# Modulated transformer block: windowed attention, pooled mixing, gates and layer norm

A Trainium2 kernel in Tile, and a series of changes to it. Each change is traced through the code, then its result is given.

The kernel multiplies a 2048 by 1024 activation by its weights in quads: each quad combines half-blocks of weights and activations into seven products (`B11`, `T1`, `T2`, `B21`, `T3`, `B22`, `T4`) that accumulate in PSUM banks `q.a`, `q.b` and `q.c`. Every operand of these products is split into a high and a low `F32R` part, and `mm3` issues three matmuls per slice on `pe`. `head` computes the shift and scale columns of `mod`, prepares the activation sets in SBUF and already runs the first products of the opening pair of quads. `run` then walks the list of products one tick at a time, with `at` and `defer` placing splits, casts, stores and weight folding between them. Tracked accesses to tiles order the engines, and tags with a fixed `bufs` count bound how many tiles live at once.

## The inputs

The reference program's inputs, by name, type and shape:

~~~text
x: float32 [1, 2048, 1024]
c: float32 [1, 1024]
rel_bias: float32 [32, 16]
w_ada: float32 [1, 1024, 3072]
b_ada: float32 [1, 3072]
w_in: float32 [1, 1024, 6400]
sinks: float32 [1, 16]
w_pool_mix: float32 [1, 4, 256, 256]
pool_scale: float32 [1, 1024]
w_attn_proj: float32 [1, 1024, 1024]
w_pool_proj: float32 [1, 1024, 1024]
w_out: float32 [1, 1024, 1024]
ln_gain: float32 [1, 1024]
ln_bias: float32 [1, 1024]
~~~

## The kernel

This version passes the check below. Parts that the changes do not touch are left out, as marked.

~~~python
import math
from contextlib import ExitStack
from itertools import cycle
import numpy as np
import concourse.bass as bass
import concourse.tile as tile
from concourse import mybir
from concourse.masks import make_identity
from concourse._compat import with_exitstack
F32 = mybir.dt.float32
F32R = mybir.dt.float32r
AF = mybir.ActivationFunctionType
ALU = mybir.AluOpType
PSUM = bass.MemoryType.PSUM
DRAM = bass.MemoryType.DRAM
P = 128
D = 1024
S = 2048
KT = D // P
CH = 512
NCH = S // CH
NB = CH // P
HEADS = 16
HD = 64
WIN = 128
BUCKETS = 32
MAX_DIST = 128
BIG = 1.0e30
ALPHA = 2.0 ** 0.25
EPS = 1e-5
POOL_W = (2, 4, 8, 16)
ET = 384
TQ, TK, TV, TAG, TPG, TMA, TMP = 0, 8, 9, 10, 18, 26, 34
# ... lines 34 to 42 left out
    def __init__(self, tc, engine):
        self.tc, self.engine = tc, engine
# ... lines 45 to 70 left out
):
    nc = tc.nc
    pe, act, dve, pool, sp = (Ordered(tc, e) for e in (nc.tensor, nc.scalar, nc.vector, nc.gpsimd, nc.sync))
    dp = ctx.enter_context(tc.tile_pool(name="dp", bufs=1, space=DRAM))
    cp = ctx.enter_context(tc.tile_pool(name="cp", bufs=1))
    ps = ctx.enter_context(tc.tile_pool(name="ps", bufs=1, space=PSUM))
    wp = ctx.enter_context(tc.tile_pool(name="wp", bufs=1))
    BF16 = mybir.dt.bfloat16
    set_names = ("B11", "T1", "T2", "B21", "T3", "B22", "T4")
    def set_tile(n):
        return cp.tile([P, 4, 2, CH], F32R, tag=f"set_{n}", name=f"set_{n}")
    sets = {n: set_tile(n) for n in ("B11", "T1", "B21")}
    ident = cp.tile([P, P], F32, name="ident")
    mod = cp.tile([P, 24], F32, name="mod")
    nsink = cp.tile([P, HEADS], F32, name="nsink")
    psc = cp.tile([P, KT], F32, name="psc")
    mhalf = cp.tile([P, 1], F32, name="mhalf")
    warm = cp.tile([P, 1], F32, name="warm")
    wmix_d = dp.tile([KT, P, KT, P], F32, name="wmix_d")
    e_d = dp.tile([HEADS, ET], F32, name="e_d")
    e_rep = dp.tile([P, HEADS, ET], F32, name="e_rep")
    gate_d = dp.tile([KT, P], F32, name="gate_d")
    SUM_ORDER = ("B11", "B21", "B22", "T3", "T1", "T4", "T2")
    POOL_ORDER = ("B11", "T1", "B21", "B22", "T3", "T2", "T4")
    class SetStore:
        def __init__(self, name, order=SUM_ORDER):
            self.t = dp.tile([7, 4, P, CH], F32, name=name)
            self.slot = {n: i for i, n in enumerate(order)}
        def put(self, name, i, src):
            sp.dma_start(self.t[self.slot[name], i], src)
# ... lines 101 to 103 left out
        def half(self, name, h):
            return self.t[self.slot[name], 2 * h : 2 * h + 2].rearrange("i p c -> p i c")
# ... lines 106 to 108 left out
    gates_d = {n: dp.tile([2, KT, 2, P, CH], F32, name=f"{n}_d") for n in ("ag", "pg", "ma", "mp")}
    q_d = dp.tile([2, KT, 2, 2, P, CH], F32, name="q_d")
    k_d = dp.tile([2, P, 2, D], F32, name="k_d")
    v_d = dp.tile([2, P, 2, 2 * NB, P], F32, name="v_d")
    px_d = dp.tile([KT, P, S], F32, name="px_d")
    pw_d = dp.tile([KT, P, S], F32, name="pw_d")
    sums_d = dp.tile([36, P, 2, CH], F32, name="sums_d")
    y_d = dp.tile([S // P, P, KT, P], F32, name="y_d")
    def cols(t, n):
        return t[:, n * CH : (n + 1) * CH]
    def cols2(t, n):
        return t[:, n * D : (n + 1) * D]
    def as32(ap):
        return ap.bitcast(F32)
    def low(engine, dst, src, hi):
        engine.tensor_tensor(dst, src, as32(hi), ALU.subtract)
    def mm(*args, **kw):
        pe.matmul(*args, **kw)
    def mm3(acc, whi, wlo, uhi, ulo, start, stop, **kw):
        mm(acc, whi, uhi, start=start, stop=False, **kw)
        mm(acc, whi, ulo, start=False, stop=False, **kw)
        mm(acc, wlo, uhi, start=False, stop=stop, **kw)
    def bank(tag="mm"):
        if tag in ("c1", "pv"):
            return phase_ps["now"].tile([P, CH], F32, tag=tag, bufs=phase_ps["pv"] if tag == "pv" else 1, name=tag)
        return ps.tile([P, CH], F32, tag=tag, bufs=4 if tag == "mm" else 1, name=tag)
    phase_ps = {}
    class Pools:
# ... lines 137 to 139 left out
        def __enter__(self):
            self.stack = ExitStack()
            self.t = self.stack.enter_context(tc.tile_pool(name=self.name, bufs=1, reuse_waits="tile"))
            phase_ps["now"] = self.stack.enter_context(
                tc.tile_pool(name=self.name + "_ps", bufs=1, space=PSUM, reuse_waits="tile")
# ... lines 145 to 147 left out
        def __exit__(self, *e):
            self.stack.close()
        def weights(self):
            return wp.tile([P, 4, CH], F32, tag="W", bufs=2, name="W")
        def last(self, own):
            return (self.t if own else wp).tile([P, CH], F32, tag="A22", bufs=2, name="A22")
        def split(self, extra):
            if extra:
                return self.t.tile([P, D], F32R, tag="wx", bufs=self.bufs["wx"], name="w_set")
            return wp.tile([P, D], F32R, tag="wset", bufs=4, name="w_set")
        def turn_of(self, ring):
            return next(self.turns[ring]) if ring in self.turns else None
        def spare(self, dt=F32):
            room = self.turn_of("spare")
            if room is not None:
                return room
            return self.t.tile([P, D], dt, tag="spare", bufs=self.bufs["spare"], name="spare")
        def pair(self):
            t = self.t.tile([P, D], F32, tag="spare", bufs=self.bufs["spare"], name="spare")
            return [x.bitcast(F32R) for x in by_halves(t)]
        def two_halves(self):
            if "v" in self.turns:
                return next(self.turns["v"])()
            return self.t.tile([P, D], F32, tag="spare", bufs=self.bufs["spare"], name="spare").bitcast(F32R)
        def own(self, name="x", dt=F32, tag="x"):
            return self.t.tile([P, CH], dt, tag=tag, bufs=self.bufs[tag], name=name)
        def c(self, name="c", dt=F32):
            return self.own(name, dt, "c")
        def scratch(self):
            return self.t.tile([P, D], BF16, tag="scratch", bufs=1, name="scratch")
        def p(self, name):
            return self.own(name, F32, "p")
# ... lines 180 to 184 left out
    def by_halves(t):
        return cols(t, 0), cols(t, 1)
    class Quad:
        def __init__(self, srcs, consume, sums=None, again=False):
            self.srcs, self.consume, self.sums, self.again = srcs, consume, sums, again
            self.at, self.parts, self.rings, self.opened, self.prefetch = {}, {}, {}, False, None
            self.summed = False
        def load_w(self, ph, q=sp, a12=True):
# ... lines 193 to 199 left out
            else:
                q.dma_start(x[:, 0, :], self.srcs[0][:, 0:CH])
        def load_last(self, ph, own, q=sp):
            self.a22 = ph.last(own)
            q.dma_start(self.a22, self.srcs[1][:, CH:])
        def sum1(self, e=pool):
            e.tensor_tensor(self.w[:, 1, :], self.w[:, 2, :], self.a22, ALU.add)
# ... lines 207 to 211 left out
        def keep_sum(self, n):
            if self.sums is not None and not self.again:
                sp.dma_start(self.sums[:, n, :], self.w[:, 1 + n, :])
        def late(self, e=pool):
            x = self.w
            e.tensor_tensor(x[:, 3, :], x[:, 3, :], x[:, 1, :], ALU.subtract)
        def first(self):
            return self.w[:, 0:2]
        def second(self):
            return self.w[:, 1::2]
        def third(self):
            return self.w[:, 2:4]
    def halves(hi, lo):
        return [(hi[:, x * CH : (x + 1) * CH], lo[:, x * CH : (x + 1) * CH]) for x in range(2)]
    def by_two(t):
        return t.rearrange("p (a c) -> p a c", a=2)
    def pair_split(ph, raw):
# ... lines 229 to 231 left out
        return halves(hi, lo)
    def product(acc, w, name, first=False, i0=0, i1=4, beat=None):
        t = sets[name]
        hi, lo = w
        for i in range(i0, i1):
            cols = slice(i * P, (i + 1) * P)
            mm3(
                acc,
                hi[:, cols],
                lo[:, cols],
                t[:, i, 0, :],
                t[:, i, 1, :],
                first and i == 0,
                i == 3,
                skip_group_check=True,
            )
            if beat:
                beat()
    now, due, hooks, mids = [0], [], {}, {}
    def defer(ticks, f, local=False):
        due.append((now[0] + ticks, len(due), f, local))
    def run_due(every=False, local=False):
        while due and (every or any(d[0] <= now[0] or local and d[3] for d in due)):
            d = min((d for d in due if every or d[0] <= now[0] or local and d[3]), key=lambda d: d[:2])
            due.remove(d)
            d[2]()
    def at(p, f):
        assert p >= now[0], (p, now[0])
        hooks.setdefault(int(p), []).append(f)
# ... lines 261 to 263 left out
    def tick():
        for f in hooks.pop(now[0], ()):
            f()
        now[0] += 1
        run_due()
    STAGES = (("F", ("B11", "T1")), ("S", ("T2", "B21")), ("Th", ("T3", "B22")), ("L", ("T4",)))
    def plan(phases):
# ... lines 271 to 318 left out
        for q, kind, p, end in stages:
# ... lines 320 to 339 left out
            if z and kind == "Th":
                loads.setdefault(lo + 1, []).append((z, "w"))
                z.loaded = lo + 1
            wait = z and not z.own and not q.own
            if z and kind == ("L" if wait else "Th"):
                loads.setdefault(lo + 1, []).append((z, "last"))
                sum_at[z] = max(z.loaded, lo + 1) + 2
# ... lines 347 to 352 left out
        return products, before, loads
    def split_part(ph, q, kind, part):
        if part == 0 and kind in q.parts:
            q.made = kind
        if kind == getattr(q, "made", None):
            return
        raw = {"F": q.first, "S": q.second, "Th": q.third, "L": lambda: q.a22}[kind]()
        if kind == "L":
            if part == 0:
                t = q.parts["L"] = ph.split(*q.rings[kind])
                act.copy(t[:, 0:CH], raw)
            else:
                t = q.parts["L"]
                low(dve, t[:, CH:], raw, t[:, 0:CH])
            return
        if part == 0:
            hi, lo = q.parts[kind] = [ph.split(x) for x in q.rings[kind]]
            act.copy(by_two(hi), raw)
            return
        hi, lo = q.parts[kind]
        low(pool if kind == "Th" and not q.pair and not q.tail else dve, by_two(lo), raw, by_two(hi))
        if kind == "F":
            q.mid(pool)
            defer(2, lambda q=q: q.keep_sum(1))
        if kind == "S":
            q.late(pool)
    def weights_of(q, kind, h):
        if kind == "L":
            t = q.parts["L"]
            return t[:, 0:CH], t[:, CH:]
        hi, lo = q.parts[kind]
        return cols(hi, h), cols(lo, h)
    def behind(ph, q, kind, h):
        if kind == "F":
            if h == 0:
                q.c = bank(("lg", "c1")[q.x] if q.pair else "mm")
                if q.x and ph.fresh:
                    t = sets["B11"][:, 0, 0, :]
                    mm(q.c, t[:, 0:P], t, start=True, stop=True, skip_group_check=True)
                    ph.fresh = False
                act.copy(q.c, q.a)
            else:
                q.p5 = ph.p("p5")
                act.copy(q.p5, q.b)
        elif kind == "S":
            if h == 0:
                if not q.summed:
                    dve.tensor_tensor(q.b, q.c, q.p5, ALU.add)
            else:
                q.consume(ph, 0, 0, q.a)
        elif kind == "Th":
            if h == 0:
                dve.tensor_tensor(q.p5, q.c, q.p5, ALU.add)
                q.consume(ph, 1, 1, q.p5)
            else:
                q.consume(ph, 0, 1, q.b)
        else:
            q.consume(ph, 1, 0, q.c)
    LATER = {(0, "S"): 5, (1, "S"): 4, (1, "Th"): 5, (1, "L"): 2}
    def run(phases, products, before, loads):
        starts = {z["first"]: z for z in phases}
        ph, leave, beat = None, None, None
        for p, (q, kind, h, name) in enumerate(products):
            if p in starts:
                phase = starts[p]
                if phase["pools"] is not ph:
                    if ph:
                        if leave:
                            leave()
                        run_due(True)
                        ph.__exit__(None, None, None)
                    ph = phase["pools"].__enter__()
                leave, beat = None, None
                more = phase["enter"](ph, phase)
                if more:
                    beat, leave = more
            assert now[0] == p
            done = q.opened and kind in "FS"
            for z, k, part in before.get(p, ()):
                if not (z.opened and k in "FS"):
                    split_part(ph, z, k, part)
            for z, what in loads.get(p, ()):
                if what == "w":
                    z.load_w(ph)
                elif what == "last":
                    z.load_last(ph, z.own)
                elif what == "sum":
                    if not z.again:
                        z.sum1()
                        defer(1, lambda z=z: z.keep_sum(0))
                else:
                    z.prefetch(ph, *what)
            if done:
                if kind == "S" and h:
                    at(p + LATER[q.x, "S"], lambda q=q: behind(ph, q, "S", 1))
                if kind == "F":
                    now[0] += 1
                    continue
            else:
                if kind == "F" and h == 0:
                    q.a, q.b = bank(), bank()
                acc = {"B11": "a", "T1": "b", "T2": "c", "B21": "a", "T3": "c", "B22": "b", "T4": "c"}[name]
                product(getattr(q, acc), weights_of(q, kind, h), name, kind == "F", beat=beat)
                for f in mids.pop(p, ()):
                    f()
                if q.opened and kind == "L" and q.x:
                    at(p + LATER[q.x, kind], lambda q=q: behind(ph, q, "L", 0))
                elif q.opened and (q.x, kind) in LATER and not h:
                    at(p + 1, lambda q=q: dve.tensor_tensor(q.p5, q.c, q.p5, ALU.add))
                    at(p + LATER[q.x, kind], lambda q=q: q.consume(ph, 1, 1, q.p5))
                else:
                    behind(ph, q, kind, h)
            tick()
        run_due(True)
        ph.__exit__(None, None, None)
    TURNS = (
# ... lines 469 to 471 left out
    def turn_sets(base, store):
        def raw(name, half):
            sp.dma_start(as32(sets[name][:, 2 * half : 2 * half + 2, 1, :]), store.half(name, half))
        def split(name, half):
            t = sets[name][:, 2 * half : 2 * half + 2]
            act.copy(t[:, :, 0, :], as32(t[:, :, 1, :]))
            low(dve, t[:, :, 1, :], as32(t[:, :, 1, :]), t[:, :, 0, :])
# ... lines 479 to 482 left out
    def kv_quad(s):
        def keep_k(ph, t, src):
            hi, lo = ph.pair()
            act.copy(hi, src)
            low(dve, lo, src, hi)
            defer(2 if s else 1, lambda: [sp.dma_start(cols(k_d[s, :, n, :], t), as32(x)) for n, x in enumerate((hi, lo))])
        def turn_v(ph, t, vt):
            vtp = bank(("pv", "pt")[t]).rearrange("p (b a d) -> p b a d", b=NB, a=2)
            for b in range(NB):
                pe.transpose(vtp[:, b].rearrange("p a d -> p (a d)"), vt[:, b * P : (b + 1) * P], ident)
            v = ph.two_halves()
            hi, lo = (v.rearrange("p (a b n d) -> p n b a d", a=2, b=NB, n=2)[:, n] for n in range(2))
            act.copy(hi, vtp)
            low(dve, lo, vtp, hi)
            v = as32(v).rearrange("p (a b d) -> p a b d", a=2, b=NB)
            q = sp if s else act
            defer(1, lambda: [q.dma_start(v_d[s, :, a, NB * t : NB * (t + 1)], v[:, a]) for a in range(2)])
        def consume(ph, mi, t, src):
            if mi == 0:
                keep_k(ph, t, src)
            else:
                vt = ph.own("vt") if s == 0 else cols(ph.spare(), 0)
                act.activation(vt, src, AF.Copy, scale=0.5)
                defer(2 if s or not t else 3, lambda: turn_v(ph, t, vt))
        return Quad((win[TK], win[TV]), consume)
    def q_quad(s, m):
        def consume(ph, mi, t, src):
            ring = "x" if (s, m, mi, t) == (0, 0, 1, 1) else "c"
            hi, lo = (ph.own(name, F32R, ring) for name in ("q_hi", "q_lo"))
            act.activation(hi, src, AF.Copy, scale=-0.125)
            dve.scalar_tensor_tensor(lo, src, -0.125, as32(hi), ALU.mult, ALU.subtract)
            defer(2 if m else 1, lambda: [sp.dma_start(q_d[s, m + mi, t, n], as32(x)) for n, x in enumerate((hi, lo))])
        kept = (sums_d[1 + m // 2], s == 1) if m else ()
        return Quad((win[TQ + m], win[TQ + m + 1]), consume, *kept)
    def gate_quad(s, name, base, m, full):
        def consume(ph, mi, t, src):
            g = ph.c("sig")
            act.activation(g, src, AF.Tanh, scale=0.5)
            if full:
                dve.scalar_tensor_tensor(g, g, 1.0, src, ALU.add, ALU.mult)
            defer(2, lambda: sp.dma_start(gates_d[name][s, m + mi, t], g))
        kept = sums_d[5 + (base + m - TAG) // 2], s == 1
        return Quad((win[base + m], win[base + m + 1]), consume, *kept)
    def mix_quad(s, m):
        def consume(ph, mi, t, src):
            x = ph.c("px")
            act.activation(x, src, AF.Copy, scale=psc[:, m + mi : m + mi + 1])
            defer(2, lambda: sp.dma_start(px_d[m + mi, :, (2 * s + t) * CH : (2 * s + t + 1) * CH], x))
        return Quad(tuple(wmix_d[m + i].rearrange("p k d -> p (k d)") for i in range(2)), consume, sums_d[21 + m // 2], s == 1)
    def wide(ph, i):
        return ph.t.tile([P, D], F32, tag=f"wide{i}", bufs=1, name=f"wide{i}")
    ta, vec, zs = {}, {}, {}
    def attn_quad(s, m):
        g = {}
        def prefetch(ph, mi, t):
            g[mi, t] = ph.c("ga")
            sp.dma_start(g[mi, t], gates_d["ma"][s, m + mi, t])
        def consume(ph, mi, t, src):
            k = m + mi
            if k not in ta:
                ta[k] = wide(ph, k)
            dve.scalar_tensor_tensor(cols(ta[k], t), g.pop((mi, t)), 1.0, src, ALU.add, ALU.mult)
# ... lines 545 to 547 left out
    def pool_quad(s, m):
        g = {}
        def prefetch(ph, mi, t):
            g[mi, t] = ph.c("gp")
            sp.dma_start(g[mi, t], gates_d["mp"][s, m + mi, t])
        def consume(ph, mi, t, src):
            x = g.pop((mi, t))
            dve.scalar_tensor_tensor(src, x, 1.0, src, ALU.add, ALU.mult)
            dst = cols(ta[m + mi], t)
            dve.tensor_tensor(dst, src, dst, ALU.add)
            k = 8 * s + 4 * t
            to = y_d[k : k + 4, :, m + mi, :].rearrange("s p q -> p s q")
            defer(3, lambda: sp.dma_start(to, dst.rearrange("p (s q) -> p s q", s=4)), True)
# ... lines 561 to 567 left out
    def norm_row(ph, row, z):
        def small(name):
            return ph.t.tile([P, 1], F32, tag=name, bufs=4, name=name)
        total, down, rs = (small(x) for x in ("total", "down", "rs"))
        def sums():
            act.activation(z, z, AF.Copy, accum_out=total)
            act.activation(down, total, AF.Copy, scale=-1.0 / D)
        def squares():
            act.activation(ph.scratch(), z, AF.Square, bias=down, accum_out=rs)
# ... lines 577 to 580 left out
        def scale():
            dve.scalar_tensor_tensor(z, z, rs, vec["lnb"], ALU.mult, ALU.add)
# ... lines 583 to 588 left out
    def stats_of(ph, row):
        if row not in stat:
            stat[row] = ph.t.tile([P, 16], F32, tag=f"stat{row}", bufs=1, name="stat")
        return stat[row]
    def last_stats(ph, row, n, zn):
        dve.bn_stats(stats_of(ph, row)[:, 6 * n : 6 * n + 6], zn)
# ... lines 595 to 614 left out
        def centre():
            dve.scalar_tensor_tensor(z, z, mv[:, 0:1], vec["gain"], ALU.subtract, ALU.mult)
# ... lines 617 to 623 left out
    def out_quad(k):
        def consume(ph, mi, n, src):
            row = k + mi
            z, n_done = zs[row]
            zs[row][1] += 1
            zn = cols(z, n)
            dve.scalar_tensor_tensor(zn, zn, ALPHA, src, ALU.mult, ALU.add)
            if row in (14, 15):
                last_stats(ph, row, n, zn)
            if n_done:
                if row in (14, 15):
                    last_norm(ph, row, z)
                elif row > 11:
                    norm_of_last(ph, row, z)
                else:
                    norm_row(ph, row, z)
        return Quad(tuple(y_d[k + i].rearrange("p k q -> p (k q)") for i in range(2)), consume)
    def bias_rows():
        room = cp.tile([P, 4 * D], F32, tag="set_T2", name="head_T2")
# ... lines 643 to 657 left out
    def spread_bias(j, q):
        q.dma_start(e_rep[:, 2 * j : 2 * j + 2, :], e_d[2 * j : 2 * j + 2, :].partition_broadcast(P))
    def overlay(ph, s, n_slots):
        tp = ph.t
        U = 2 * NB
        N = KT * U
        kvt, qts, bts = {}, {}, {}
        marks, Es, Ls, pts, xs, pvs, outs, ags, kept = {}, {}, {}, {}, {}, {}, {}, {}, {}
        def load_k(kv):
            k = kvt["k"] = tp.tile([P, 2, D + s * P], F32R, tag="kk", bufs=1, name="kk")
# ... lines 668 to 676 left out
        def load_v(kv):
            v = kvt["v"] = tp.tile([P, 2 * NB + s, P], F32R, tag="vv", bufs=1, name="vv")
# ... lines 679 to 682 left out
        def load_q(h):
# ... lines 684 to 686 left out
            q = qts[h] = tp.tile([P, 2, 2 * P], F32R, tag="qs", bufs=2, name="qs")
# ... lines 688 to 690 left out
        def load_bias(j):
            if j >= KT:
                return
            bt = bts[j] = tp.tile([P, 2, 2 * P], F32, tag="bt", bufs=1, name="bt")
            e_src = e_rep[:, 2 * j : 2 * j + 2, :]
            sp.dma_start(bt, bass.AP(e_src.tensor, e_src.offset + P - 1, [[HEADS * ET - 1, P], [ET, 2], [1, 2 * P]]))
        def new_l(n):
            if n < N:
                j = n // U
                room = tp.tile([P, 2 * 257 + 4], F32, tag="L", bufs=3, name="L")
# ... lines 701 to 703 left out
        def k0_of(n):
            return P if s == 0 and n % U == 0 else 0
# ... lines 706 to 727 left out
        def transposes(n):
            L = Ls.pop(n)
            pt = ps.tile([P, 2, 2, P], F32, tag="pt", bufs=1, name="pt")
# ... lines 731 to 752 left out
        def step(n):
# ... lines 754 to 762 left out
            if pt is not None:
                h0 = k0_of(n - 2) // P
                hi = tp.tile([P, 2, 2, P], F32R, tag="pth", bufs=1, name="pth")
                lo = tp.tile([P, 2, 2, P], F32R, tag="ptl", bufs=1, name="ptl")
# ... lines 767 to 769 left out
            if n - 3 in pvs:
                o2 = tp.tile([HD, 2, P], F32, tag="o2", bufs=1, name="o2")
                act.copy(o2, pvs[n - 3][HD:])
            if lg is not None:
                j, e0 = n // U, k0_of(n)
                L = Ls[n]
# ... lines 776 to 798 left out
            if o2 is not None:
                pv = pvs.pop(n - 3)
                jj, tt, bb = (n - 3) // U, (n - 3) // NB % 2, (n - 3) % NB
                if bb == 0:
                    outs[jj, tt] = tp.tile([P, CH], F32, tag="st", bufs=5, name="st")
                if bb == 1:
                    ags[jj, tt] = tp.tile([P, CH], F32, tag="ag", bufs=1, name="ag")
# ... lines 806 to 819 left out
        def beat():
            n, credit, rest = state
            if rest:
                state[2] -= 1
                return
            state[1] += rate
            if state[1] >= 1 and n < N + 3:
                step(n)
                state[0] += 1
                state[1] -= 1
                if n == N // 2 - 1:
                    load_k(1)
                    state[2] = 8
                if n == N // 2 + 2:
                    load_v(1)
                    state[2] = 5
# ... lines 836 to 846 left out
    def sums_job(ph, store, i, c, load, scale):
        C2, job = CH // 2, {}
        at_c = slice(c * C2, (c + 1) * C2)
        def keep(name, n, b):
            store.put_all(name, n, i, at_c, job["u"][:, b : b + n])
        def fetch():
            u = job["u"] = ph.t.tile([P, 4, C2], F32, tag="ux", bufs=ph.bufs["ux"], name="ux")
            for r in range(2):
                load(u[:, 2 * r : 2 * r + 2, :], 4 * r + i, at_c)
        def work(r):
            scale(job["u"][:, 2 * r : 2 * r + 2, :], 4 * r + i)
        def sub(o, a, b):
# ... lines 859 to 873 left out
        def load(u, k, at_c):
            sp.dma_start(u, xt[1, k].rearrange("p (h c) -> p h c", h=2)[:, :, at_c])
        def scale(u, k):
            act.activation(u, u, AF.Identity, bias=mod[:, k : k + 1], scale=mod[:, KT + k : KT + k + 1])
        for n in range(8):
            steps(first, 1 + 11 * n, sums_job(ph, u1_d, n // 2, n % 2, load, scale))
    def output_sums(ph, first, c, space):
        row = {}
        def gate_cols(c):
            row[0] = ph.t.tile([P, 2, CH // 2], F32, tag="gr", bufs=1, name="gr")
            src = gate_d.rearrange("(n k) p -> n (k p)", n=2)[:, c * CH // 2 : (c + 1) * CH // 2]
            sp.dma_start(row[0], src.partition_broadcast(P))
        def load(u, k, at_c):
            sp.dma_start(u, wout[k].rearrange("n p c -> p n c")[:, :, at_c])
        def scale(u, k):
            dve.tensor_tensor(u, u, row[0], ALU.mult)
# ... lines 890 to 892 left out
    def pool_job(ph, s, m, t, kept):
        g, w, i, half, job = m // 2, POOL_W[m // 2], m // 2, m % 2, {}
        def fetch():
            vb = job["v"] = ph.t.tile([P, 16 + CH], F32, tag="vb", bufs=2, name="vb")
            c0 = (2 * s + t) * CH
            if c0:
                sp.dma_start(vb, px_d[m, :, c0 - 16 : c0 + CH])
            else:
                sp.dma_start(vb[:, 16:], px_d[m, :, 0:CH])
# ... lines 902 to 904 left out
        def moving():
# ... lines 906 to 909 left out
            else:
                start = ph.t.tile([P, 1], F32, tag="hs", bufs=2, name="hs")
# ... lines 912 to 915 left out
        def gated():
            z = job["z"]
            if (half, t) == (0, 0):
                kept[i] = ph.t.tile([P, 4, CH], F32, tag="kept", bufs=2, name="kept")
# ... lines 920 to 922 left out
        whole = slice(0, CH)
        def sums():
            z, k = job["z"], kept[i]
            if t == 0:
# ... lines 927 to 956 left out
    def fold_parts(ph, base):
        m = {}
        def mix_at(g):
            return cols(rooms["raw"], 3)
        def piece(j):
            return cols(rooms["raw"], j % 3)
        def fetch(g, n):
            src = wpt[g, n // 2].rearrange("p (c x) -> p c x", c=2)[:, :, n % 2 * 256 : (n % 2 + 1) * 256]
            sp.dma_start(piece(4 * g + n).rearrange("p (c x) -> p c x", c=2), src)
        def split_mix(g):
            m[g] = by_halves(ph.spare().bitcast(F32R))
            hi, lo = m[g]
            act.copy(hi, mix_at(g))
            low(dve, lo, mix_at(g), hi)
        def parts(j):
            return by_halves(cols2(rooms["w"], j % 2))
        def split(j):
            hi, lo = parts(j)
            act.copy(hi, piece(j))
            low(dve, lo, piece(j), hi)
        accs = {}
        def fold(g, n):
            j = 4 * g + n
            mhi, mlo = m[g]
            hi, lo = parts(j)
            acc = accs[j] = bank(("pt", "pv")[j % 2]).rearrange("p (e c) -> p e c", e=2)
            for e in range(2):
                for ct in range(2):
                    a0 = ct * 256 + e * P
                    at_m = slice(ct * 256, (ct + 1) * 256)
                    mm3(acc[:, e], hi[:, a0 : a0 + P], lo[:, a0 : a0 + P], mhi[:, at_m], mlo[:, at_m], ct == 0, ct == 1)
        def keep(g, n):
            st = ph.own("st").rearrange("p (m e d) -> p m e d", m=2, e=2)
            act.copy(st.rearrange("p m e d -> p e m d"), accs.pop(4 * g + n).rearrange("p e (m d) -> p e m d", m=2))
            dst = wmix_d[2 * g : 2 * g + 2, :, 2 * n : 2 * n + 2, :].rearrange("m p k d -> p m k d")
            act.dma_start(dst, st)
        split_at, mixed = [], []
        for j in range(16):
            g, n = divmod(j, 4)
            p = base + (10 + j if j < 8 else 14 + j // 2)
            early = 2 if j < 8 else 1
            if n == 0:
                at(max(base, p - 4, *mixed), lambda g=g: sp.dma_start(mix_at(g), mix[g]))
            split_at.append(p - early + (j < 5))
            at(max(base, p - early - 3, *split_at[-4:-3]), lambda g=g, n=n: fetch(g, n))
            if n == 0:
                mixed = [p - 1]
                at(p - 1, lambda g=g: split_mix(g))
            if j < 5:
                mids.setdefault(p - 1, []).append(lambda j=j: split(j))
            else:
                at(p - early, lambda j=j: split(j))
            at(p, lambda g=g, n=n: fold(g, n))
            mids.setdefault(p + 1, []).append(lambda g=g, n=n: keep(g, n))
    def modulate(u, k):
        act.activation(u, u, AF.Identity, bias=mod[:, k : k + 1], scale=mod[:, KT + k : KT + k + 1])
    def gate_modulation(base):
        def room(j):
            return cols(rooms["small"], j % 2)
        def fetch(j):
            sp.dma_start(room(j), cols(wada[2 * KT + j // 2], j % 2))
        def work(j):
            m = mod[:, 2 * KT + j // 2 : 2 * KT + j // 2 + 1]
            w = room(j)
            dve.tensor_tensor_reduce(w, w, cols(rooms["cb"], j % 2), 1.0, m, ALU.mult, ALU.add, m)
        def gate_row():
            dve.tensor_scalar(mod[:, 2 * KT :], mod[:, 2 * KT :], 0.5, None, ALU.mult)
        then = [8 + j for j in range(10)] + [18, 19, 20, 20, 21, 22]
        for j, p in enumerate(then):
            at(base + p, lambda j=j: fetch(j))
            at(base + (p + 2 if j < 11 else (p, 20, 21, 22, 22, 23)[j - 10]), lambda j=j: work(j))
        at(base + 24, gate_row)
    def gate_out(ph):
        turned = bank("pt")[0:KT, 0:P]
        row = ph.t.tile([KT, P], F32, tag="row", bufs=1, name="row")
        pe.transpose(turned, mod[:, 2 * KT :], ident)
        act.copy(row, turned)
        defer(1, lambda: sp.dma_start(gate_d, row))
    def chunk_quads(s):
# ... lines 1036 to 1039 left out
        ag, pg = gates("ag", TAG, True), gates("pg", TPG, True)
        ma, mp = gates("ma", TMA, False), gates("mp", TMP, False)
        start = [[kv_quad(s), q[0]], [ag[0], pg[0]]]
        alone = [q[2], ag[2], x[0], x[2], q[4], ag[4], x[4], q[6], ag[6], x[6], pg[2], ma[0], ma[2]]
        end = [[pg[4], pg[6]], [ma[4], ma[6]], [mp[0], mp[2]], [mp[4], mp[6]]]
        return start, [[z] for z in alone], end
    PE_SCALE = (5, 6)
    def head(ph, grp):
        ct = ph.t.tile([P, KT], F32, tag="ct", bufs=1, name="ct")
        sg = ph.t.tile([P, KT], F32, tag="sg", bufs=1, name="sg")
        cb = rooms["cb"] = ph.t.tile([P, D], F32, tag="cb", bufs=1, name="cb")
        big = ph.t.tile([P, 2 * D], F32, tag="big", bufs=1, name="head_big")
        more_big = ph.t.tile([P, 2 * D], F32, tag="big2", bufs=1, name="head_big2")
        small = ph.t.tile([P, 2 * D], F32, tag="small", bufs=1, name="head_small")
        early = [cp.tile([P, 4 * D], F32, tag=f"set_{n}", name=f"head_{n}") for n in ("T4", "T3", "B22")]
# ... lines 1055 to 1067 left out
        for h in range(2):
# ... lines 1069 to 1072 left out
            act.copy(cols(cb, h), row)
        dve.tensor_scalar(mod[:, KT:], mod[:, KT:], 1.0, None, ALU.add)
        dve.tensor_scalar(psc, psc, 0.5, None, ALU.mult)
        xs, ts, sums, starts = {}, {}, {}, []
        def load(k):
            for w, m in zip(ws[k], (k, KT + k)):
                sp.dma_start(w, (wadat if m < KT or k in PE_SCALE else wada)[m])
            if k in (0, 1, 6, 7):
                t = ph.spare() if k < 2 else late[k - 6]
                xs[k] = cols(t, 0), cols(t, 1)
                sp.dma_start(t, xt[0, k])
                return
            if k < 4:
                xs[k] = [ph.c("x"), ph.c("x") if k == 2 else ph.own()]
            else:
                xs[k] = [ph.own(), ph.last(True)]
            for h, x in enumerate(xs[k]):
                sp.dma_start(x, cols(xt[0, k], h))
        def pe_modulation(k):
            sums[k] = bank(("pv", "pt")[k % 2])
            for n in range(2 if k in PE_SCALE else 1):
                for i in range(KT):
                    at_i = slice(i * P, (i + 1) * P)
                    mm(sums[k][:, n : n + 1], ws[k][n][:, at_i], ct[:, i : i + 1], start=i == 0, stop=i == KT - 1)
        def scale_sum(k):
            if k in PE_SCALE:
                return
            m = KT + k
            w = ws[k][1]
            dve.tensor_tensor_reduce(w, w, cb, 1.0, mod[:, m : m + 1], ALU.mult, ALU.add, mod[:, m : m + 1])
        def shift_sum(k):
            n = 2 if k in PE_SCALE else 1
            m = mod[:, k : k + 1 + (n - 1) * KT : KT]
            dve.tensor_tensor(m, m, sums[k][:, 0:n], ALU.add)
        def modulate_x(k):
            for h, x in enumerate(xs[k]):
                if k < 4 and h:
                    continue
                act.activation(x, x, AF.Identity, bias=mod[:, k : k + 1], scale=mod[:, KT + k : KT + k + 1])
        def minus(dst, a, b):
            dve.tensor_tensor(dst, a, b, ALU.subtract)
        def parts(name, i, src):
            split_set(name, i, src, (act, dve))
        def difference(k):
# ... lines 1117 to 1122 left out
        def first_low(k):
            hi, lo = sets["T1"][:, k, 0, :], sets["T1"][:, k, 1, :]
            dve.scalar_tensor_tensor(lo, ts[k], mod[:, KT + k : KT + k + 1], as32(hi), ALU.mult, ALU.subtract)
        def b11_cast(k):
            act.copy(sets["B11"][:, k, 0, :], xs[k][0])
        def b11_low(k):
            low(dve, sets["B11"][:, k, 1, :], xs[k][0], sets["B11"][:, k, 0, :])
        def t3_sum(i):
            minus(xs[i][0], ts[i], xs[i][0])
        opened = [[bank(), bank(), None, None] for q in grp]
        def products(i, *which):
            for x in which:
                w, (a, b, _, _) = starts[x], opened[x]
                product(a, w[0], "B11", True, i, i + 1)
                product(b, w[1], "T1", True, i, i + 1)
        for k in range(KT):
# ... lines 1139 to 1142 left out
            if k in (4, 5):
                sp.dma_start(grp[k - 4].w[:, 3, :], grp[k - 4].srcs[0][:, CH:])
        def cast_pair(raw):
            hi, lo = ph.split(False), ph.split(False)
            act.copy(by_two(hi), raw)
            return hi, lo
        def low_pair(raw, pair):
            hi, lo = pair
            low(dve, by_two(lo), raw, by_two(hi))
            return halves(hi, lo)
# ... lines 1153 to 1155 left out
        def seed(x):
            o, p5, t = opened[x], ph.p("p5"), sets["B11"][:, 0, 0, :]
            acc = bank("c1" if x else "lg")
            mm(acc, t[:, 0:P], t, start=True, stop=True, skip_group_check=True)
            o[2:] = acc, o[3], p5
            act.copy(acc, o[0])
            act.copy(p5, o[1])
        def second_pair(x):
            raw = grp[x].second()
            opened[x][3] = low_pair(raw, cast_pair(raw))[::-1]
        def more(x, i):
            a, b, c, w, _ = opened[x]
            product(c, w[1], "T2", False, i, i + 1)
            product(a, w[0], "B21", False, i, i + 1)
        def half_sets(k):
            return ("B21", xs[k][0]), ("T2", ts[k - 4])
        def second_sum(k):
            dve.scalar_tensor_tensor(ts[k - 4], ts[k - 4], sg[:, k - 4 : k - 3], xs[k][1], ALU.mult, ALU.add)
        def cast(k, h):
            name, src = half_sets(k)[h]
            act.copy(sets[name][:, k - 4, 0, :], src)
        def rest_of(k, h):
            name, src = half_sets(k)[h]
            low(dve, sets[name][:, k - 4, 1, :], src, sets[name][:, k - 4, 0, :])
        def set_cast(name, i, src):
            act.copy(sets[name][:, i, 0, :], src)
        def set_low(name, i, src):
            low(dve, sets[name][:, i, 1, :], src, sets[name][:, i, 0, :])
# ... lines 1184 to 1235 left out
        modulate_x(3)
        grp[1].mid(dve)
        first_low(3)
        b11_cast(3)
        pe_modulation(4)
        b11_low(3)
        scale_sum(4)
        shift_sum(4)
        products(3, 0, 1)
        sets["T3"] = set_tile("T3")
        modulate_x(4)
        cast(4, 0)
        second_sum(4)
        rest_of(4, 0)
        raws = [q.second() for q in grp]
        pairs = [cast_pair(raws[0])]
        cast(4, 1)
        opened[0][3] = low_pair(raws[0], pairs[0])[::-1]
        rest_of(4, 1)
        seed(0)
        pairs.append(cast_pair(raws[1]))
        t3_sum(0)
        opened[1][3] = low_pair(raws[1], pairs[1])[::-1]
        grp[0].late(dve)
        seed(1)
        pe_modulation(5)
        shift_sum(5)
        modulate_x(5)
        sets["B22"] = set_tile("B22")
        pe_modulation(6)
        more(0, 0)
        more(1, 0)
        cast(5, 0)
        second_sum(5)
        rest_of(5, 0)
        cast(5, 1)
        scale_sum(6)
        shift_sum(6)
        rest_of(5, 1)
        modulate_x(6)
        set_cast("T3", 0, xs[0][0])
        pe_modulation(7)
        more(0, 1)
        more(1, 1)
        cast(6, 0)
# ... lines 1281 to 1323 left out
        set_cast("B22", 3, xs[7][1])
        set_low("B22", 2, xs[6][1])
        set_low("B22", 3, xs[7][1])
        def t4_sums():
            for i in range(4):
                minus(xs[4 + i][0], xs[4 + i][0], ts[i])
            sets["T4"] = set_tile("T4")
        dve.tensor_scalar(nsink, nsink, -1.0, None, ALU.mult)
        return (4, t4_sums), (4, lambda: [parts("T4", i, xs[4 + i][0]) for i in range(4)])
    def first_start(ph, phase):
        rest = head(ph, phase["groups"][0])
        base = phase["base"]
        for x, q in enumerate(phase["groups"][0]):
            q.rings["L"] = [False]
            mids.setdefault(base + 6 + x, []).append(lambda q=q: [split_part(ph, q, "L", part) for part in range(2)])
        rooms["raw"] = ph.t.tile([P, 2 * D], F32, tag="big", bufs=1, name="room_raw")
        rooms["w"] = ph.t.tile([P, 2 * D], F32R, tag="big2", bufs=1, name="room_w")
        def small_room():
            rooms["small"] = ph.t.tile([P, 2 * D], F32, tag="small", bufs=1, name="room_small")
        ph.turns["v"] = cycle([lambda: cols2(rooms["small"], 1).bitcast(F32R)])
        for n, f in rest:
            at(base + n, f)
        at(base + 5, small_room)
        for j in range(2):
            at(base + 10 + j, lambda j=j: spread_bias(j, act))
        fold_parts(ph, base)
        gate_modulation(base)
    def second_start(ph, phase):
        output_sums(ph, phase["first"], 0, 5.4)
# ... lines 1353 to 1362 left out
    def finish_chunk(s, store):
        def enter(ph, phase):
# ... lines 1365 to 1369 left out
            else:
                fix = kept["fix"] = ph.t.tile([P, 4, 16], F32, tag="fix", bufs=1, name="fix")
# ... lines 1372 to 1378 left out
    def out_part(i, store):
# ... lines 1380 to 1395 left out
        return enter
    def pairs(make):
        return [[make(m), make(m + 2)] for m in (0, 4)]
    phases = []
    def phase(pools, groups, enter, woven=False):
        phases.append({"pools": pools, "groups": groups, "enter": enter, "woven": woven})
    for s in range(2):
# ... lines 1403 to 1419 left out
_INS = ['xt', 'xr', 'c', 'ccol', 'relT', 'wadat', 'wada', 'bada', 'win', 'wpt', 'sinks', 'mix', 'pscale', 'wap', 'wpp', 'wout', 'gain', 'lnb']
_OUT = (S, D)
def kernel(**inputs):
# ... lines 1423 to 1427 left out
    wi = a["w_in"][0]
    def m_tiles(w, order=range(KT)):
        return w.reshape(KT, P, -1, P)[list(order)].transpose(2, 1, 0, 3).reshape(-1, P, D)
    by_halves = (0, 2, 4, 6, 1, 3, 5, 7)
    pin = 2 * D + 2 * P
    laid = {
        "xt": x.reshape(2, 2, CH, KT, P).transpose(0, 3, 4, 1, 2).reshape(2, KT, P, 2 * CH),
        "xr": x,
        "c": a["c"][0],
        "ccol": a["c"][0].reshape(KT, P).T,
        "relT": a["rel_bias"].T,
        "wadat": m_tiles(a["w_ada"][0][:, : 16 * P]),
        "wada": a["w_ada"][0].T.reshape(24, P, D),
        "bada": a["b_ada"][0].reshape(24, P).T,
        "win": np.concatenate([m_tiles(wi[:, :pin]), m_tiles(wi[:, pin + D :])]),
        "wpt": wi[:, pin : pin + D].T.reshape(4, 2, P, 2, CH).transpose(0, 3, 2, 1, 4).reshape(4, 2, P, D),
        "sinks": a["sinks"][0],
# ... lines 1445 to 1454 left out
    for name in _INS:
        v = np.ascontiguousarray(laid[name])
        arrays[f"in_{name}_dram"] = v
        args.append(nc.dram_tensor(f"in_{name}_dram", v.shape, mybir.dt.from_np(v.dtype), kind="ExternalInput").ap())
    args.append(nc.dram_tensor("out_0_dram", _OUT, F32, kind="ExternalOutput").ap())
# ... lines 1460 to 1464 left out
~~~

## The check

Each version is built for the chip and then run in the instruction-level simulator with its race detector on. The run must end, and the outputs must be finite and agree with the reference within bounds. A version can fail by a data race (a PSUM bank conflict among them), a semaphore race, a deadlock, NaN or inf, wrong values, a read of memory that it has not written, or a refusal by the build. The simulator fills memory that was never written with NaN and refuses most reads of bytes that still belong to an earlier tile. Tile gives a tile its slot at its first write; tiles of one tag take their slots in the order in which the code first writes them, while other ready work may be reordered; a deadlock over slots is found when the kernel is built.

## Change 1, to the kernel above

~~~diff
--- before.py
+++ after.py
@@ -1263,6 +1263,7 @@
         modulate_x(5)
         sets["B22"] = set_tile("B22")
         pe_modulation(6)
+        second_pair(1)
         more(0, 0)
         more(1, 0)
         cast(5, 0)
@@ -1273,7 +1274,9 @@
         shift_sum(6)
         rest_of(5, 1)
         modulate_x(6)
+        t3_sum(0)
         set_cast("T3", 0, xs[0][0])
+        grp[0].late(dve)
         pe_modulation(7)
         more(0, 1)
         more(1, 1)
~~~

The change adds, in `head`, a call of `second_pair(1)` after `pe_modulation(6)` and calls of `t3_sum(0)` and `grp[0].late(dve)` around `set_cast("T3", 0, xs[0][0])`, leaving the earlier code in place. Two things are to be checked: whether the `wset` ring can give `second_pair(1)` its slots before `more` runs, and whether `xs[0][0]` and `grp[0].w[:, 3, :]` hold the intended differences when read.

`split(False)` draws from tag `wset`, which has `bufs=4`. The kept `cast_pair(raws[0])` and `cast_pair(raws[1])` request four tiles. The added call replaces `opened[1][3]` before any `more` has run, so the tiles of `pairs[1]` have their last access in `low_pair`; their two slots can pass on while `pairs[0]` keeps the other two. Of the lines between, only `grp[0].late(dve)` writes a `w` tile, so `grp[1].second()` still yields the same weights. This place holds.

`t3_sum(0)` is `minus(xs[0][0], ts[0], xs[0][0])`, in place. Both calls follow `second_sum(4)`, which sets `ts[0]`; `second_sum(5)` touches `ts[1]`. The first call leaves t - x, and the second forms t - (t - x) = x. `set_cast("T3", 0, xs[0][0])` therefore puts x into slice 0 of `T3`, and the opening quads' `product` on `T3` multiplies it.

A second fault comes one line later in the code: `late` subtracts `w[:, 1, :]` again, so the second block of `third()` of `grp[0]` holds w3 - 2·w1. Both errors are finite and ordered, and they give wrong values.

Verdict: it gives wrong values.

Result: the version gave wrong values.

~~~text
output 0 (1, 2048, 1024): relative error 6.536e-01 (under 2e-2 is asked for); farthest at (0, 357, 680): 11.908172607421875 for -21.372398376464844
~~~

## Change 2, to the kernel above

~~~diff
--- before.py
+++ after.py
@@ -1244,25 +1244,21 @@
         products(3, 0, 1)
         sets["T3"] = set_tile("T3")
         modulate_x(4)
+        pe_modulation(5)
         cast(4, 0)
+        seed(0)
+        scale_sum(5)
+        shift_sum(5)
         second_sum(4)
         rest_of(4, 0)
-        raws = [q.second() for q in grp]
-        pairs = [cast_pair(raws[0])]
         cast(4, 1)
-        opened[0][3] = low_pair(raws[0], pairs[0])[::-1]
         rest_of(4, 1)
-        seed(0)
-        pairs.append(cast_pair(raws[1]))
-        t3_sum(0)
-        opened[1][3] = low_pair(raws[1], pairs[1])[::-1]
-        grp[0].late(dve)
+        second_pair(0)
         seed(1)
-        pe_modulation(5)
-        shift_sum(5)
         modulate_x(5)
         sets["B22"] = set_tile("B22")
         pe_modulation(6)
+        second_pair(1)
         more(0, 0)
         more(1, 0)
         cast(5, 0)
@@ -1273,7 +1269,9 @@
         shift_sum(6)
         rest_of(5, 1)
         modulate_x(6)
+        t3_sum(0)
         set_cast("T3", 0, xs[0][0])
+        grp[0].late(dve)
         pe_modulation(7)
         more(0, 1)
         more(1, 1)
~~~

The change reorders this stretch of `head`, moving `pe_modulation(5)` and `seed(0)` earlier, splitting the second weights through `second_pair`, and moving `t3_sum(0)` and `late` later. Two things are to be checked: whether each `second_pair` finds free `wset` slots and reads `w[:, 3, :]` before `late` changes it, and whether `mod` columns 5 and `KT + 5` are complete, with `scale_sum(5)` as defined, before `modulate_x(5)`.

`products(3, 0, 1)` multiplies slice 3, the last that `product` takes, of the first weights. After it `second_pair(0)` and `second_pair(1)` each call `split(False)` twice, four tiles for the four slots of `wset`, and both calls stand before `more(0, 0)`. `second_pair(0)` reads `w[:, 1::2]` of `grp[0]` ahead of `grp[0].late(dve)`, and no line between the old and the new reading place changes `grp[1].w`. `seed` now finds `o[3]` as `None`, and `second_pair` fills `opened[x][3]` before `more` unpacks it. `t3_sum(0)` runs once, after `second_sum(4)` and before its `set_cast`.

`PE_SCALE` is `(5, 6)`, so `load(5)` brings `wadat[5]` and `wadat[13]`, and `pe_modulation(5)` fills two columns of its bank with 16 matmuls. `scale_sum(5)` returns at `if k in PE_SCALE`. `shift_sum(5)` adds both columns into `mod[:, 5:14:8]`, which are columns 5 and 13, ahead of `modulate_x(5)`. The bank is `pt`; the lines that `pe_modulation(5)` jumps over claim only the banks `lg` and `c1`. Both places hold.

Verdict: it passes the check.

Result: the version passed the check.

## Change 3, to the kernel above

This one passes the check and is taken as given; a later change starts from it.

~~~diff
--- before.py
+++ after.py
@@ -979,7 +979,7 @@
             j = 4 * g + n
             mhi, mlo = m[g]
             hi, lo = parts(j)
-            acc = accs[j] = bank(("pt", "pv")[j % 2]).rearrange("p (e c) -> p e c", e=2)
+            acc = accs[j] = bank(("pv", "pt")[j % 2]).rearrange("p (e c) -> p e c", e=2)
             for e in range(2):
                 for ct in range(2):
                     a0 = ct * 256 + e * P
@@ -990,24 +990,18 @@
             act.copy(st.rearrange("p m e d -> p e m d"), accs.pop(4 * g + n).rearrange("p e (m d) -> p e m d", m=2))
             dst = wmix_d[2 * g : 2 * g + 2, :, 2 * n : 2 * n + 2, :].rearrange("m p k d -> p m k d")
             act.dma_start(dst, st)
-        split_at, mixed = [], []
         for j in range(16):
             g, n = divmod(j, 4)
-            p = base + (10 + j if j < 8 else 14 + j // 2)
-            early = 2 if j < 8 else 1
+            p = base + min(8 + j, 22)
+            early = 2 if j < 15 else 1
             if n == 0:
-                at(max(base, p - 4, *mixed), lambda g=g: sp.dma_start(mix_at(g), mix[g]))
-            split_at.append(p - early + (j < 5))
-            at(max(base, p - early - 3, *split_at[-4:-3]), lambda g=g, n=n: fetch(g, n))
+                at(max(base, p - 4), lambda g=g: sp.dma_start(mix_at(g), mix[g]))
+            at(max(base, p - early - 3), lambda g=g, n=n: fetch(g, n))
             if n == 0:
-                mixed = [p - 1]
                 at(p - 1, lambda g=g: split_mix(g))
-            if j < 5:
-                mids.setdefault(p - 1, []).append(lambda j=j: split(j))
-            else:
-                at(p - early, lambda j=j: split(j))
+            at(p - early, lambda j=j: split(j))
             at(p, lambda g=g, n=n: fold(g, n))
-            mids.setdefault(p + 1, []).append(lambda g=g, n=n: keep(g, n))
+            at(p + 1, lambda g=g, n=n: keep(g, n))
     def modulate(u, k):
         act.activation(u, u, AF.Identity, bias=mod[:, k : k + 1], scale=mod[:, KT + k : KT + k + 1])
     def gate_modulation(base):
~~~

## Change 4, on top of change 3

This one passes the check and is taken as given; later changes start from it.

~~~diff
--- before.py
+++ after.py
@@ -408,7 +408,7 @@
                 q.consume(ph, 0, 1, q.b)
         else:
             q.consume(ph, 1, 0, q.c)
-    LATER = {(0, "S"): 5, (1, "S"): 4, (1, "Th"): 5, (1, "L"): 2}
+    LATER = (3, 4)
     def run(phases, products, before, loads):
         starts = {z["first"]: z for z in phases}
         ph, leave, beat = None, None, None
@@ -444,7 +444,7 @@
                     z.prefetch(ph, *what)
             if done:
                 if kind == "S" and h:
-                    at(p + LATER[q.x, "S"], lambda q=q: behind(ph, q, "S", 1))
+                    at(p + LATER[q.x], lambda q=q: behind(ph, q, "S", 1))
                 if kind == "F":
                     now[0] += 1
                     continue
@@ -453,15 +453,7 @@
                     q.a, q.b = bank(), bank()
                 acc = {"B11": "a", "T1": "b", "T2": "c", "B21": "a", "T3": "c", "B22": "b", "T4": "c"}[name]
                 product(getattr(q, acc), weights_of(q, kind, h), name, kind == "F", beat=beat)
-                for f in mids.pop(p, ()):
-                    f()
-                if q.opened and kind == "L" and q.x:
-                    at(p + LATER[q.x, kind], lambda q=q: behind(ph, q, "L", 0))
-                elif q.opened and (q.x, kind) in LATER and not h:
-                    at(p + 1, lambda q=q: dve.tensor_tensor(q.p5, q.c, q.p5, ALU.add))
-                    at(p + LATER[q.x, kind], lambda q=q: q.consume(ph, 1, 1, q.p5))
-                else:
-                    behind(ph, q, kind, h)
+                behind(ph, q, kind, h)
             tick()
         run_due(True)
         ph.__exit__(None, None, None)
@@ -485,7 +477,7 @@
             hi, lo = ph.pair()
             act.copy(hi, src)
             low(dve, lo, src, hi)
-            defer(2 if s else 1, lambda: [sp.dma_start(cols(k_d[s, :, n, :], t), as32(x)) for n, x in enumerate((hi, lo))])
+            defer(2, lambda: [sp.dma_start(cols(k_d[s, :, n, :], t), as32(x)) for n, x in enumerate((hi, lo))])
         def turn_v(ph, t, vt):
             vtp = bank(("pv", "pt")[t]).rearrange("p (b a d) -> p b a d", b=NB, a=2)
             for b in range(NB):
@@ -495,8 +487,7 @@
             act.copy(hi, vtp)
             low(dve, lo, vtp, hi)
             v = as32(v).rearrange("p (a b d) -> p a b d", a=2, b=NB)
-            q = sp if s else act
-            defer(1, lambda: [q.dma_start(v_d[s, :, a, NB * t : NB * (t + 1)], v[:, a]) for a in range(2)])
+            defer(2, lambda: [sp.dma_start(v_d[s, :, a, NB * t : NB * (t + 1)], v[:, a]) for a in range(2)])
         def consume(ph, mi, t, src):
             if mi == 0:
                 keep_k(ph, t, src)
@@ -507,8 +498,7 @@
         return Quad((win[TK], win[TV]), consume)
     def q_quad(s, m):
         def consume(ph, mi, t, src):
-            ring = "x" if (s, m, mi, t) == (0, 0, 1, 1) else "c"
-            hi, lo = (ph.own(name, F32R, ring) for name in ("q_hi", "q_lo"))
+            hi, lo = ph.c("q_hi", F32R), ph.c("q_lo", F32R)
             act.activation(hi, src, AF.Copy, scale=-0.125)
             dve.scalar_tensor_tensor(lo, src, -0.125, as32(hi), ALU.mult, ALU.subtract)
             defer(2 if m else 1, lambda: [sp.dma_start(q_d[s, m + mi, t, n], as32(x)) for n, x in enumerate((hi, lo))])
@@ -1015,10 +1005,10 @@
             dve.tensor_tensor_reduce(w, w, cols(rooms["cb"], j % 2), 1.0, m, ALU.mult, ALU.add, m)
         def gate_row():
             dve.tensor_scalar(mod[:, 2 * KT :], mod[:, 2 * KT :], 0.5, None, ALU.mult)
-        then = [8 + j for j in range(10)] + [18, 19, 20, 20, 21, 22]
-        for j, p in enumerate(then):
-            at(base + p, lambda j=j: fetch(j))
-            at(base + (p + 2 if j < 11 else (p, 20, 21, 22, 22, 23)[j - 10]), lambda j=j: work(j))
+        for j in range(2 * KT):
+            p = base + 6 + j
+            at(p, lambda j=j: fetch(j))
+            at(p + 2, lambda j=j: work(j))
         at(base + 24, gate_row)
     def gate_out(ph):
         turned = bank("pt")[0:KT, 0:P]
@@ -1037,7 +1027,7 @@
         alone = [q[2], ag[2], x[0], x[2], q[4], ag[4], x[4], q[6], ag[6], x[6], pg[2], ma[0], ma[2]]
         end = [[pg[4], pg[6]], [ma[4], ma[6]], [mp[0], mp[2]], [mp[4], mp[6]]]
         return start, [[z] for z in alone], end
-    PE_SCALE = (5, 6)
+    PE_SCALE = (6, 7)
     def head(ph, grp):
         ct = ph.t.tile([P, KT], F32, tag="ct", bufs=1, name="ct")
         sg = ph.t.tile([P, KT], F32, tag="sg", bufs=1, name="sg")
@@ -1151,7 +1141,7 @@
             o, p5, t = opened[x], ph.p("p5"), sets["B11"][:, 0, 0, :]
             acc = bank("c1" if x else "lg")
             mm(acc, t[:, 0:P], t, start=True, stop=True, skip_group_check=True)
-            o[2:] = acc, o[3], p5
+            o[2:] = acc, None, p5
             act.copy(acc, o[0])
             act.copy(p5, o[1])
         def second_pair(x):
@@ -1238,25 +1228,21 @@
         products(3, 0, 1)
         sets["T3"] = set_tile("T3")
         modulate_x(4)
+        pe_modulation(5)
         cast(4, 0)
+        seed(0)
+        scale_sum(5)
+        shift_sum(5)
         second_sum(4)
         rest_of(4, 0)
-        raws = [q.second() for q in grp]
-        pairs = [cast_pair(raws[0])]
         cast(4, 1)
-        opened[0][3] = low_pair(raws[0], pairs[0])[::-1]
         rest_of(4, 1)
-        seed(0)
-        pairs.append(cast_pair(raws[1]))
-        t3_sum(0)
-        opened[1][3] = low_pair(raws[1], pairs[1])[::-1]
-        grp[0].late(dve)
+        second_pair(0)
         seed(1)
-        pe_modulation(5)
-        shift_sum(5)
         modulate_x(5)
         sets["B22"] = set_tile("B22")
         pe_modulation(6)
+        second_pair(1)
         more(0, 0)
         more(1, 0)
         cast(5, 0)
@@ -1267,7 +1253,9 @@
         shift_sum(6)
         rest_of(5, 1)
         modulate_x(6)
+        t3_sum(0)
         set_cast("T3", 0, xs[0][0])
+        grp[0].late(dve)
         pe_modulation(7)
         more(0, 1)
         more(1, 1)
@@ -1323,13 +1311,10 @@
                 minus(xs[4 + i][0], xs[4 + i][0], ts[i])
             sets["T4"] = set_tile("T4")
         dve.tensor_scalar(nsink, nsink, -1.0, None, ALU.mult)
-        return (4, t4_sums), (4, lambda: [parts("T4", i, xs[4 + i][0]) for i in range(4)])
+        return (4, t4_sums), (5, lambda: [parts("T4", i, xs[4 + i][0]) for i in range(4)])
     def first_start(ph, phase):
         rest = head(ph, phase["groups"][0])
         base = phase["base"]
-        for x, q in enumerate(phase["groups"][0]):
-            q.rings["L"] = [False]
-            mids.setdefault(base + 6 + x, []).append(lambda q=q: [split_part(ph, q, "L", part) for part in range(2)])
         rooms["raw"] = ph.t.tile([P, 2 * D], F32, tag="big", bufs=1, name="room_raw")
         rooms["w"] = ph.t.tile([P, 2 * D], F32R, tag="big2", bufs=1, name="room_w")
         def small_room():
~~~

## Change 5, on top of change 4

~~~diff
--- before.py
+++ after.py
@@ -247,7 +247,7 @@
             )
             if beat:
                 beat()
-    now, due, hooks, mids = [0], [], {}, {}
+    now, due, hooks = [0], [], {}
     def defer(ticks, f, local=False):
         due.append((now[0] + ticks, len(due), f, local))
     def run_due(every=False, local=False):
@@ -1005,10 +1005,10 @@
             dve.tensor_tensor_reduce(w, w, cols(rooms["cb"], j % 2), 1.0, m, ALU.mult, ALU.add, m)
         def gate_row():
             dve.tensor_scalar(mod[:, 2 * KT :], mod[:, 2 * KT :], 0.5, None, ALU.mult)
-        for j in range(2 * KT):
-            p = base + 6 + j
-            at(p, lambda j=j: fetch(j))
-            at(p + 2, lambda j=j: work(j))
+        then = [8 + j for j in range(10)] + [18, 19, 20, 20, 21, 22]
+        for j, p in enumerate(then):
+            at(base + p, lambda j=j: fetch(j))
+            at(base + (p + 2 if j < 11 else (p, 20, 21, 22, 22, 23)[j - 10]), lambda j=j: work(j))
         at(base + 24, gate_row)
     def gate_out(ph):
         turned = bank("pt")[0:KT, 0:P]
@@ -1027,7 +1027,7 @@
         alone = [q[2], ag[2], x[0], x[2], q[4], ag[4], x[4], q[6], ag[6], x[6], pg[2], ma[0], ma[2]]
         end = [[pg[4], pg[6]], [ma[4], ma[6]], [mp[0], mp[2]], [mp[4], mp[6]]]
         return start, [[z] for z in alone], end
-    PE_SCALE = (6, 7)
+    PE_SCALE = (5, 6)
     def head(ph, grp):
         ct = ph.t.tile([P, KT], F32, tag="ct", bufs=1, name="ct")
         sg = ph.t.tile([P, KT], F32, tag="sg", bufs=1, name="sg")
~~~

The change deletes the `mids` dictionary, spreads the fetches and reductions of `gate_modulation` over an explicit tick list, and sets `PE_SCALE` to `(5, 6)`. Two things are to be checked: whether each `work(j)` is issued before `fetch(j + 2)` refills its half of `rooms["small"]` and before `gate_row`, and whether every scale column of `mod` is summed exactly once, with the matching `wadat` or `wada` layout.

`room(j)` is half `j % 2` of the first 1024 columns of `rooms["small"]`; `turn_v` writes the other 1024. Counted from `base`, fetches stand at ticks 8 to 17 for j = 0 to 9, then 18, 19, 20, 20, 21, 22. Works stand at 10 to 20 for j = 0 to 10, then 20, 21, 22, 22, 23. Each `work(j)` is later than its `fetch(j)` and shares its tick with `fetch(j + 2)`; the loop registers it earlier, and `tick` runs hooks in that order. `gate_row` follows at 24. No slot is requested, and every access waits on earlier code only.

With `(5, 6)`, `load` brings `wadat[13]` and `wadat[14]`, within the 16 tiles of `wadat`. `pe_modulation` sums two columns for k = 5 and 6, `scale_sum` returns for both, and `shift_sum` adds into columns 5, 13 and 6, 14. For k = 7, `load` takes `wada[15]`, the row layout that `scale_sum` reduces against `cb`, and `shift_sum` reads only column 0 of its bank. The kernel above passes with this tuple, so column 15 gets its sum. After the `mids` deletion no printed line names it.

Verdict: it passes the check.

Result: the version passed the check.
